# A change to a kernel

A Trainium2 kernel in raw Bass. Each change is traced through the code before it is run; then its result is given, and at the end why.

## The inputs

From the reference program:

~~~python
D_MODEL = 1024
BATCH = 1
SEQ = 512
DEPTH = 2
CTX_LEN = 256
GRID_W = 64
HEAD_DIM = 64
N_MIXERS = 4
GROUP_WIDTH = D_MODEL // N_MIXERS
GROUP_HEADS = GROUP_WIDTH // HEAD_DIM
Q_BLOCK = 128
MLA_NOPE = HEAD_DIM
MLA_ROPE = HEAD_DIM // 2
MLA_V = HEAD_DIM
MLA_KV_RANK = D_MODEL // 8
SWA_KV_HEADS = GROUP_HEADS // 2
SWA_WINDOW = 128
SWA_BLOCK = 128
NA_KH = 8
NA_KW = 16
NA_QB_W = 16
NA_KB_W = NA_QB_W + NA_KW
RET_CHUNK = 128
PEER_HEADS = 8
PEER_NKEYS = 128
PEER_EXPERTS = PEER_NKEYS * PEER_NKEYS
PEER_TOPK = 16
PEER_DKEY = 256
PEER_TOKEN_BLOCK = 128
ADA_CHUNKS = 6
ROPE_BASE = 10000.0
EPS = 1e-6
NEG_INF = -1e30
IN_SPLITS = (
    GROUP_HEADS * (MLA_NOPE + MLA_ROPE),
    MLA_KV_RANK,
    MLA_ROPE,
    GROUP_HEADS * HEAD_DIM,
    SWA_KV_HEADS * HEAD_DIM,
    SWA_KV_HEADS * HEAD_DIM,
    GROUP_WIDTH,
    GROUP_WIDTH,
    GROUP_WIDTH,
    GROUP_WIDTH,
    GROUP_WIDTH,
    GROUP_WIDTH,
    GROUP_WIDTH,
    GROUP_WIDTH,
)
def setup_inputs(seed: int = 0) -> dict:
    key = jax.random.key(seed)
    ks = jax.random.split(key, 26)
    f32 = jnp.float32
    L, D, H = DEPTH, D_MODEL, GROUP_HEADS
    nrm = lambda k, shape, s: jax.random.normal(k, shape, f32) * s
    gain = lambda k, shape: 1.0 + 0.02 * jax.random.normal(k, shape, f32)
    decay0 = jnp.asarray(np.log(2.0 ** (5 + np.arange(H)) - 1.0), f32)
    return {
        "x": nrm(ks[0], (BATCH, SEQ, D), 1.0),
        "c": nrm(ks[1], (BATCH, D), 1.0),
        "ctx": nrm(ks[2], (BATCH, CTX_LEN, D), 1.0),
        "c_ctx": nrm(ks[3], (D,), 1.0),
        "ada_w": nrm(ks[4], (L, D, ADA_CHUNKS * D), 0.5 * D ** -0.5),
        "ada_b": nrm(ks[5], (L, ADA_CHUNKS * D), 0.01),
        "norm_mix_g": gain(ks[6], (L, D)),
        "w_in": nrm(ks[7], (L, D, IN_WIDTH), D ** -0.5),
        "mla_kv_norm_g": gain(ks[8], (L, MLA_KV_RANK)),
        "mla_w_ukv": nrm(ks[9], (L, MLA_KV_RANK, H * (MLA_NOPE + MLA_V)), MLA_KV_RANK ** -0.5),
        "swa_sink": nrm(ks[10], (L, H), 0.5),
        "na_rpb": nrm(ks[11], (L, H, 2 * NA_KH - 1, 2 * NA_KW - 1), 0.1),
        "ret_decay_f": decay0 + nrm(ks[12], (L, H), 0.1),
        "ret_decay_b": decay0 + nrm(ks[13], (L, H), 0.1),
        "ret_gn_f": gain(ks[14], (L, GROUP_WIDTH)),
        "ret_gn_b": gain(ks[15], (L, GROUP_WIDTH)),
        "mix_beta": gain(ks[16], (L, D)),
        "w_out": nrm(ks[17], (L, D, D), D ** -0.5),
        "norm_ffn_g": gain(ks[18], (L, D)),
        "peer_wq": nrm(ks[19], (L, D, PEER_HEADS * PEER_DKEY), D ** -0.5),
        "peer_k1": nrm(ks[20], (L, PEER_NKEYS, PEER_DKEY // 2), (PEER_DKEY // 2) ** -0.5),
        "peer_k2": nrm(ks[21], (L, PEER_NKEYS, PEER_DKEY // 2), (PEER_DKEY // 2) ** -0.5),
        "peer_u": nrm(ks[22], (L, PEER_EXPERTS, D), D ** -0.5),
        "peer_v": nrm(ks[23], (L, PEER_EXPERTS, D), 0.5),
        "final_norm_g": gain(ks[24], (D,)),
    }
def setup_inputs(seed=0):
    import zlib
    import numpy as np
    out = dict(_drawn_inputs(seed))
    spreads = {}
    factors = {'ada_b': 2.798,
     'norm_mix_g': 4.054,
     'mla_kv_norm_g': 8.0,
     'swa_sink': 8.0,
     'na_rpb': 8.0,
     'ret_gn_f': 7.492,
     'ret_gn_b': 7.307,
     'mix_beta': 5.813,
     'norm_ffn_g': 24.704,
     'final_norm_g': 8.216}
    for name, (base, spread) in spreads.items():
        noise = np.random.default_rng([zlib.crc32(name.encode()), seed]).standard_normal(out[name].shape)
        drawn = base * np.exp(spread * noise) if base else spread * noise
        out[name] = jnp.asarray(drawn.astype(out[name].dtype))
    for name, factor in factors.items():
        out[name] = (out[name] * factor).astype(out[name].dtype)
    return out
~~~

## The kernel

This version passes the check below. Parts that the changes do not touch are left out, as marked.

~~~python
from contextlib import ExitStack
import numpy as np
import concourse.bass as bass
from concourse import mybir
F32 = mybir.dt.float32
U32 = mybir.dt.uint32
ALU = mybir.AluOpType
ACT = mybir.ActivationFunctionType
AX = mybir.AxisListType.X
P = 128
D = 1024
KD = D // P
LAYERS = 2
NCTX, NLAT = 256, 512
TILES = (NCTX + NLAT) // P
CT = NCTX // P
TOK = NCTX + NLAT
HEADS, HD = 4, 64
GW = HEADS * HD
MLA_QK = 96
GRID = 64
ROWS = NLAT // GRID
NA_PITCH = 48
IN_WIDTH = 3104
C_QCKV, C_KR, C_SWA, C_NAQK, C_NAV_RQ, C_RKV, C_GATE = 0, 512, 544, 1056, 1568, 2080, 2592
IN_CHUNKS = (C_QCKV, C_SWA, C_NAQK, C_NAV_RQ, C_RKV, C_GATE)
CH = 512
GROUP_K = 4
# ... lines 29 to 32 left out
MOD_ORDER = ("mla", "swa", "na")
MOD_PAIRS = {"mla": (0, 1, 3, 4, 6, 7, 9, 10), "swa": (0, 2, 4, 6, 8, 10), "na": (0, 2, 4, 6, 8, 10)}
MOD_KINDS = {"mla": (0, MOD_FIRST, 8), "swa": (1, 0, 6), "na": (1, 6, 6)}
MOD_MOST = 8
MOD_WIDE = 2 * (MOD_MOST - 1)
PH, NKEYS, TOPK = 8, 128, 16
SLOTS = PH * TOPK
# ... lines 40 to 44 left out
HEADS_UPFRONT = 2
HEAD_PAIRS = TOPK // 2
BLOCKS_A_PAIR = 3
# ... lines 48 to 53 stand in the diff
def col_starts():
    first = np.clip(np.arange(4) * 16 - 8, 0, GRID - 16)
    return [int(v) for v in np.minimum(first, GRID - 32)]
# ... lines 57 to 118 left out
def first_layer_counts():
    c = {}
    for value, names in (
# ... lines 122 to 133 left out
        (16 * 2, "nt rtab gt gt2"),
        (16 * 8, "small"),
# ... lines 136 to 147 stand in the diff
    return c
def ring_at(layer, i, s):
    n = SLOTS * (i + TILES * layer) + s
    return n % UVRING, 16 * (n // UVRING + 1), (n - UVRING) // BATCH + 1
def groups(layer):
    tiles = list(range((0, CT)[layer], TILES))
# ... lines 154 to 158 left out
def keys_at(n_, j):
    return query_done(n_, j) + 2
def scores_at(n_, j):
    return query_done(n_, j) + 5
def chosen_at(h):
# ... lines 164 to 169 stand in the diff
    per = [HEADS * TILES, HEADS * (TILES - CT)]
    return 3 * per[0] * layer + ("mla", "swa", "na").index(kind) * per[layer]
def nb_(which, layer):
    return 2 * TILES * layer + TILES * which
def width(spans):
    return sum(w for _, w in spans)
def build(nc, a, out):
    ctx = ExitStack()
    with ctx:
# ... lines 179 to 181 left out
        def S(name):
            if name not in sems:
                sems[name] = ctx.enter_context(nc.semaphore(name))
            return sems[name]
        xs = sb("xs", [P, TILES, D])
        hT = sb("hT", [P, KD, TOK])
        yT = sb("yT", [P, KD, TOK])
        wring = sb("wring", [P, WRING, GROUP_K, CH])
        ident = sb("ident", [P, P])
# ... lines 191 to 201 left out
        eps = ones[:, 4:5]
        stat = sb("stat", [P, 4, 8])
# ... lines 204 to 206 left out
        ps = ctx.enter_context(nc.psum_tensor("ps", [P, 8, 512], F32))
        def view(at, shape, dt=None):
            n = int(np.prod(shape))
            assert at + n <= X_WORDS, (at, shape)
            v = X[:, at:at + n]
            if dt is not None:
                v = v.bitcast(dt)
            if len(shape) == 2:
                v = v.rearrange("p (a b) -> p a b", b=shape[1])
            elif len(shape) == 3:
                v = v.rearrange("p (a b c) -> p a b c", b=shape[1], c=shape[2])
            elif len(shape) == 4:
                v = v.rearrange("p (a b c d) -> p a b c d", b=shape[1], c=shape[2], d=shape[3])
            return v
        K = 256
# ... lines 222 to 227 left out
        nq = view(42 * K, [2, TOK]); nk = view(48 * K, [2, TOK]); vn = view(54 * K, [9, GW])
# ... lines 229 to 234 left out
        rv = view(18 * K, [TILES, GW]); gate = view(24 * K, [TILES, 2 * GW])
# ... lines 236 to 238 left out
        on = view(87 * K, [3, 2 * GW]); osq = view(93 * K, [2 * GW]); gn = view(40 * K, [2 * GW])
        gates = view(0, [2, D]); hrow = view(62 * K, [2, D]); junk = view(70 * K, [D])
        mrow = view(87 * K, [2, CH]); adab = view(91 * K, [2, CH])
        ptab = sb("ptab", [P, 2 * P + 8])
        pick_wide = view(84 * K, [2, P]); ones_wide = view(85 * K, [P])
        krrow = view(69 * K, [TILES, MLA_QK])
# ... lines 245 to 250 stand in the diff
        i12f = view(86 * K + 64, [2, TOPK]); pos = view(86 * K + 96, [TOPK], U32); pab = view(86 * K + 112, [2, TOPK], U32)
        pabf = view(86 * K + 144, [2, TOPK]); sel = view(86 * K + 176, [2, TOPK]); gs = view(86 * K + 208, [2, PH])
        mod_late = (yT[:, 6, 0:CH], yT[:, 7, 0:CH])
        h2 = yT[:, :, :].rearrange("p a b -> p (a b)").rearrange("p (t d) -> p t d", d=D)
        norm_tables = ((h2[:, 0:4, :], h2[:, 4, :]), (view(44 * K, [4, D]), view(16 * K, [D])))
# ... lines 256 to 266 left out
        def by_columns(g):
            return wring[:, g % WRING, :, :].rearrange("p a b -> p (a b)").rearrange("p (k n) -> p k n", n=CH // 2)
        counts = first_layer_counts()
# ... lines 270 to 275 stand in the diff
        first_out = [0, CT]
        @block.sync
        def _(sp):
            sp.dma_start(cE, a["c"]).then_inc(S("c_in"), 16)
            done, halves = [], [0]
            def send(L, w, col, name, count, split):
                for half in range(2):
                    g = len(done)
                    if g >= WRING:
                        sp.wait_ge(S(done[g - WRING][0]), done[g - WRING][1])
                    w3 = w.rearrange("(k p) n -> p k n", p=P)
                    if split:
                        sp.dma_start(wring[:, g % WRING, :, :], w3[:, half * GROUP_K:(half + 1) * GROUP_K, col:col + CH]).then_inc(S(f"w{g % WRING}"), 16)
                    else:
                        c0 = col + half * CH // 2
                        sp.dma_start(by_columns(g), w3[:, :, c0:c0 + CH // 2]).then_inc(S(f"w{g % WRING}"), 16)
                    if split and half == 0:
                        halves[0] += 1
                        done.append(("w_half", halves[0]))
                    elif split:
                        done.append((name, B(name, L) + count))
                    else:
                        done.append((name, B(name, L) + count - (0 if half else 2)))
            send(0, a["ada_w"][0], 0, "mpp", 1, True)
            sp.dma_start(ident[:, :], a["c_ident"]).then_inc(S("id_in"), 16)
            sp.dma_start(xs[:, 0:CT, :], a["ctx"].rearrange("(t p) d -> p t d", p=P)).then_inc(S("in"), 16)
            sp.dma_start(xs[:, CT:TILES, :], a["x"].rearrange("(t p) d -> p t d", p=P)).then_inc(S("in"), 16)
            sp.dma_start(swam[:, :, :], a["c_swa"].rearrange("p (a b) -> p a b", b=P)).then_inc(S("in"), 16)
            sp.dma_start(ptab[:, :], a["c_pos"]).then_inc(S("in"), 16)
            sp.dma_start(rope16[:, :, :, :, :].rearrange("p a b c d -> p (a b c d)"), a["c_rope16"]).then_inc(S("in"), 16)
            sp.dma_start(rope32[:, :, :, :, :].rearrange("p a b c d -> p (a b c d)"), a["c_rope32"]).then_inc(S("in"), 16)
            sp.dma_start(iota[:, :], a["c_iota"]).then_inc(S("in"), 16)
            for c in range(1, MOD_FIRST):
                send(0, a["ada_w"][0], c * CH, "mpp", c + 1, True)
            for L in range(LAYERS):
# ... lines 311 to 317 stand in the diff
                    after = {1: mod[0:14], 3: mod[14:20]}
                stream += [(a["w_out"][L], c * CH, "op", (c + 1) * made, True) for c in range(2)]
                stream += [(a["peer_wq"][L], c * CH, "fq", 4 * (c + 1), False) for c in range(4)]
                for i, chunk in enumerate(stream):
# ... lines 322 to 330 stand in the diff
            sp.wait_ge(S("out"), 16 * (TILES - CT))
        @block.tensor
        def _(pe):
            wg = [0]
            def take(n=2):
                g = wg[0]
                for i in range(n):
                    pe.wait_ge(S(f"w{(g + i) % WRING}"), 16 * ((g + i) // WRING + 1))
                wg[0] += n
                return g
            def wsl(g, k, c0, c1):
                return wring[:, (g + k // GROUP_K) % WRING, k % GROUP_K, c0:c1]
            def rows_chunk(L, tiles, ready, between=None, ctx_from=0, free=None):
                for half in range(2):
                    g = take(1)
                    order = [(i, kk) for kk in range(GROUP_K) for i in range(len(tiles))]
                    if half:
                        order.sort()
                    for i, kk in order:
                        k, t = half * GROUP_K + kk, tiles[i]
                        if k == 0 and free:
                            free(t)
                        c0 = ctx_from if L == LAST and t < CT else 0
                        m = pe.matmul(ps[:, t, c0:CH], hT_or_y[0][:, k, t * P:(t + 1) * P],
                                      wring[:, g % WRING, kk, c0:CH], start=(k == 0), stop=(k == KD - 1))
                        if k == KD - 1 and t != tiles[-1]:
                            m.then_inc(ready, 1)
                    if half == 0:
                        m.then_inc(S("w_half"), 1)
                        if between:
                            between()
                m.then_inc(ready, 1)
            hT_or_y = [hT]
            for L in range(LAYERS):
# ... lines 365 to 392 left out
                def late_parts(kind, i):
# ... lines 394 to 397 left out
                    for half in range(2):
# ... lines 399 to 402 left out
                        m.then_inc(S("mpp" if half else "w_half"), 1)
                def late_sum(kind):
                    b, n_ = MOD_ORDER.index(kind), len(MOD_PAIRS[kind])
# ... lines 406 to 408 left out
                    pe.matmul(ps[0:2 * MOD_MOST, 6, :], bias_to[0:n_, :], mod_late[1][0:n_, :], start=False, stop=True).then_inc(S("bps"), 1)
                if L:
                    pe.wait_ge(S("layer"), L)
                else:
                    pe.wait_ge(S("silu"), 1)
# ... lines 414 to 420 stand in the diff
                        for k in range(KD):
                            m = pe.transpose(ps[:, 2 * (i % 2) + k // 4, (k % 4) * P:(k % 4 + 1) * P],
                                             rows(i, t)[:, k * P:(k + 1) * P], ident[:, :])
                        m.then_inc(S("n_ht"), 1)
                norm_transposes(0, range(TILES), lambda i, t: hrow[:, i % 2, :])
                pe.wait_ge(S("n_hT"), nb_(0, L) + TILES)
# ... lines 427 to 494 left out
                def attention(kind):
                    ab = att_base(kind, L)
                    items = attention_items(kind, L)
                    N = len(items)
# ... lines 499 to 586 left out
                for b in range(4):
# ... lines 588 to 594 left out
                    m.then_inc(S("c3"), 1)
                pe.wait_ge(S("c3e"), B("c3e", L) + 4)
                for v in range(9):
                    if v >= 2:
                        pe.wait_ge(S("vne"), B("vne", L) + v - 1)
                    first = v * P if v < CT else NCTX + HD * (v - CT)
                    for b in range(2):
                        m = pe.transpose(ps[:, 6 + v % 2, b * P:(b + 1) * P], pr[:, b, first:first + P], ident[:, :])
# ... lines 603 to 611 stand in the diff
                        for b in range(2):
                            m = pe.transpose(ps[:, 6 + t % 2, b * P:(b + 1) * P], rkr[:, t, b * P:(b + 1) * P], ident[:, :])
# ... lines 614 to 620 stand in the diff
                    if t >= lo:
                        pe.wait_ge(S("c5e"), B("c5e", L) + t - lo + 1)
                    for b in range(2):
# ... lines 624 to 712 left out
                def query(group, n_, j, k):
                    c0, N, at = group[0] * P, len(group) * P, later_cols(n_, j)
# ... lines 715 to 725 left out
                def key_scores(group, n_, j):
                    pe.wait_ge(S("fqe"), B("fqe", L) + 2 * PH * n_ + j + 1)
                    if n_ or j >= 2:
                        pe.wait_ge(S("fse"), B("fse", L) + 2 * PH * n_ + j - 1)
# ... lines 730 to 733 left out
                for j in range(2 * HEADS_UPFRONT):
                    for k in range(KD):
                        query(first, 0, j, k)
                    if j == 1:
                        pe.wait_ge(S("nse"), B("nse", L) + 2 * HEADS_UPFRONT)
                    if 1 <= j < 3:
                        key_scores(first, 0, j - 1)
# ... lines 741 to 746 stand in the diff
                        pe.wait_ge(S("evac"), B("evac", L) + i)
                    for q in range(SLOTS // BATCH):
                        s = q * BATCH
                        pe.wait_ge(S("dg"), B("dg", L) + SLOTS // BATCH * i + q + 1)
                        for h in range(2):
                            v0 = uvr[:, ring_at(L, i, s)[0], D + 512 * h:D + 512 * h + 512]
                            v1 = uvr[:, ring_at(L, i, s + 1)[0], D + 512 * h:D + 512 * h + 512]
                            ends = dict(start=(s == 0), stop=(s == SLOTS - 2))
                            pe.matmul(ps[0:HD, h, :], dg(slice(0, HD), s), v0[0:HD], **ends)
                            pe.matmul(ps[HD:P, 2 + h, :], dg(slice(HD, P), s), v0[HD:P], **ends)
# ... lines 757 to 762 stand in the diff
                        if i == 0:
                            for j in range(2 * HEADS_UPFRONT, 2 * PH):
# ... lines 765 to 776 left out
        def _(act):
# ... lines 778 to 780 left out
            def last_squares(t):
                i = t - CT
                act.wait_ge(S("xf"), B("xf", LAST) + (i + 1 if t == TILES - 1 else TILES - 1 - CT))
                nc.scalar.activation(gjunk, xs[:, t, :], ACT.Square, accum_out=stat[:, 0, t:t + 1]).then_inc(S("fsq"), 1)
                act.wait_ge(S("fsq"), i + 1)
                nc.scalar.activation(stat[:, 1, t:t + 1], stat[:, 0, t:t + 1], ACT.Sqrt, scale=1.0 / D, bias=eps[:, 0:1]).then_inc(S("frt"), 1)
            for L in range(LAYERS):
# ... lines 788 to 794 left out
                def load_late_bias(kind):
                    M, c, n_ = MOD_KINDS[kind]
# ... lines 797 to 808 left out
                def late_rows(kind):
                    b = MOD_ORDER.index(kind)
                    M, c, n_ = MOD_KINDS[kind]
                    act.wait_ge(S("mpp"), B("mpp", M) + c + n_)
                    if b:
                        act.wait_ge(S("bst"), 32 * b)
                    nc.scalar.activation(mod_late[0], ps[:, 6, :], ACT.Copy).then_inc(S("bpc"), 1)
                def late_out(kind):
                    b = MOD_ORDER.index(kind)
                    M, c, n_ = MOD_KINDS[kind]
# ... lines 819 to 821 left out
                    nc.scalar.activation(mod_late[0][0:2 * MOD_MOST, :], ps[0:2 * MOD_MOST, 6, :], ACT.Copy).then_inc(S("brow"), 1)
                    act.wait_ge(S("brow"), b + 1)
                    for s in range(2):
# ... lines 825 to 831 stand in the diff
                        act.wait_ge(S("n_sq"), nb_(tag, L) + i + 1)
                        nc.scalar.activation(stat[:, 1, t:t + 1], stat[:, 0, t:t + 1], ACT.Sqrt, scale=1.0 / D, bias=eps[:, 0:1]).then_inc(S("n_rt"), 1)
                def load_tables(M, tag):
                    act.wait_ge(S("bst"), 32 * (3 if M else 1))
                    tabs, gain = norm_tables[tag]
                    for s in range(2):
                        for w, c in ((0, 3 * tag + 1), (1, 3 * tag)):
                            act.dma_start(tabs[:, 2 * s + w, :], mods[M, s:s + 1, c * D:(c + 1) * D].partition_broadcast(P).rearrange("a b c -> a (b c)")).then_inc(S("n_tab"), 16)
                    g = a["norm_ffn_g"] if tag else a["norm_mix_g"]
                    act.dma_start(gain, g[M:M + 1, :].partition_broadcast(P).rearrange("a b c -> a (b c)")).then_inc(S("n_tab"), 16)
                if L == 0:
                    load_bias(0)
                    load_bias(1)
                    act.dma_start(norm_tables[0][1], a["norm_mix_g"][0:1, :].partition_broadcast(P).rearrange("a b c -> a (b c)")).then_inc(S("n_tab"), 16)
# ... lines 846 to 849 left out
                    squares(0, range(TILES))
                    head_rows(2)
# ... lines 852 to 858 stand in the diff
                                             ps[:, b:b + 2, :].rearrange("p a (k q) -> p (a k) q", q=P), ACT.Copy).then_inc(S("n_hT"), 1)
                if L:
# ... lines 861 to 867 left out
                nc.scalar.activation(kr_cols, ps[0:32, 6:8, :].rearrange("p a b -> p (a b)")[:, 0:TOK], ACT.Copy).then_inc(S("krx"), 1)
                act.wait_ge(S("krp"), B("krp", L) + 1)
                act.wait_ge(S("krz"), B("krz", L) + 1)
                nc.scalar.activation(krrow[:, :, HD:MLA_QK], ps[:, 7, TOK - CH:TOK - CH + 6 * 32].rearrange("p (t q) -> p t q", q=32), ACT.Copy).then_inc(S("kre"), 1)
                def q_out(t):
                    act.wait_ge(S("qt"), B("qt", L) + t - lo + 1)
                    nc.scalar.activation(qm[0:MLA_QK, :, t * P:(t + 1) * P],
                                         ps[0:MLA_QK, 6 + t % 2, :].rearrange("p (h q) -> p h q", q=P), ACT.Copy).then_inc(S("qe"), 1)
# ... lines 876 to 909 left out
                def attention(kind):
                    ab = att_base(kind, L)
                    items = attention_items(kind, L)
                    N = len(items)
                    def y_out(p):
# ... lines 915 to 918 left out
                        dst = yT[:, kb, t * P:(t + 1) * P]
                        if kind == "na" and t >= CT:
                            s0 = 2 * (t - CT)
                            dst = yT[:, kb, NCTX:TOK].rearrange("p (r s c) -> p s r c", r=ROWS, c=8)[:, s0:s0 + 2]
                            src = src.rearrange("p (s r c) -> p s r c", s=2, c=8)
                        nc.scalar.activation(dst, src, ACT.Copy, scale=beta[:, kb:kb + 1]).then_inc(S("a_ye"), 1)
                    for i in range(N + 4):
                        if i < N:
# ... lines 927 to 933 left out
                            nc.scalar.activation(pr3[:, i % 3, 0:w], ps[:, 2 * (i % 2):2 * (i % 2) + 2, :].rearrange("p a b -> p (a b)")[:, 0:w],
                                                 ACT.Exp, scale=MLA_SCALE if kind == "mla" else 1.0,
                                                 bias=att[:, 1, c:c + 1], accum_out=att[:, 2, c:c + 1]).then_inc(S("a_exp"), 1)
# ... lines 937 to 952 left out
                for b in range(4):
                    act.wait_ge(S("c2"), B("c2", L) + b + 1)
                    dst, s = (nq, 0.125) if b < 2 else (nk, 1.0)
# ... lines 956 to 959 left out
                for b in range(4):
                    act.wait_ge(S("c3"), B("c3", L) + b + 1)
                    if b < 2:
                        nc.scalar.activation(by_strip(pr[:, b, NCTX:TOK]), ps[:, b, :].rearrange("p (r s c) -> p r s c", r=ROWS, c=8), ACT.Copy)
                        nc.scalar.activation(pr[:, b, 0:NCTX], ps[:, 4 + b, 0:NCTX], ACT.Copy).then_inc(S("c3e"), 1)
                    else:
                        m = nc.scalar.activation(rq[:, b - 2, NCTX:TOK], ps[:, b, :], ACT.Copy)
                        if lo == 0:
                            m = nc.scalar.activation(rq[:, b - 2, 0:NCTX], ps[:, 4 + b, 0:NCTX], ACT.Copy)
                        m.then_inc(S("c3e"), 1)
                for v in range(9):
# ... lines 971 to 978 stand in the diff
                act.wait_ge(S("dabs"), B("dabs", L) + 1)
                nc.scalar.activation(rsm[:, 12:24], rsm[:, 0:12], ACT.Exp, scale=-1.0).then_inc(S("dex"), 1)
                act.wait_ge(S("dex"), B("dex", L) + 1)
                nc.scalar.activation(rsm[:, 24:36], rsm[:, 12:24], ACT.Ln, bias=1.0).then_inc(S("dln"), 1)
                act.wait_ge(S("lg"), B("lg", L) + 1)
                nc.scalar.activation(rsm[:, 56:64], rsm[:, 48:56], ACT.Exp).then_inc(S("kd8"), 1)
                nc.scalar.activation(rsm[:, 0:4], rsm[:, 44:48], ACT.Exp, scale=float(P)).then_inc(S("cd"), 1)
                act.wait_ge(S("rtab"), B("rtab", L) + 32)
                for d in range(2):
                    for h in range(HEADS):
                        c = 36 + 4 * d + h
                        nc.scalar.activation(dt_[:, d, h, :], rtab[:, d, :], ACT.Exp, scale=rsm[:, c:c + 1]).then_inc(S("dt"), 1)
                for b in range(2):
                    for d in range(2):
                        c = 44 + 2 * b + d
                        nc.scalar.activation(qdt[:, b, d, :], ptab[:, d * P:(d + 1) * P], ACT.Exp, scale=rsm[:, c:c + 1]).then_inc(S("qdt"), 1)
                for t in range(TILES):
# ... lines 996 to 1003 stand in the diff
                    if j < len(tiles):
                        act.wait_ge(S("oc"), B("oc", L) + j + 1)
                        if j:
                            act.wait_ge(S("gv"), B("gv", L) + j)
                        nc.scalar.activation(osq, on[:, j % 3, :], ACT.Square).then_inc(S("osq"), 1)
                    if 1 <= j <= len(tiles):
                        act.wait_ge(S("gv"), B("gv", L) + j)
                        nc.scalar.activation(rsm[:, 20:28], rsm[:, 12:20], ACT.Sqrt, scale=1.0 / HD, bias=eps[:, 0:1]).then_inc(S("gr"), 1)
# ... lines 1012 to 1017 left out
                for s in range(2):
                    act.dma_start(gates[:, s, :], mods[L, s:s + 1, 2 * D:3 * D].partition_broadcast(P).rearrange("a b c -> a (b c)")).then_inc(S("gt"), 16)
# ... lines 1020 to 1043 left out
                def load_scores(i, h):
                    n_ = 1 if i >= len(first) else 0
# ... lines 1046 to 1071 left out
                def load_gate(s):
                    act.dma_start(gtab, mods[L, s:s + 1, 5 * D:6 * D].partition_broadcast(P).rearrange("a b (c d) -> a (b c) d", d=NCTX)).then_inc(S("gt2"), 16)
                if L < LAST:
                    load_gate(0)
# ... lines 1076 to 1081 stand in the diff
                        for s in range(q * BATCH, (q + 1) * BATCH):
                            act.wait_ge(S("dot"), B("dot", L) + SLOTS * i + s + 1)
                            nc.scalar.activation(agel[:, s:s + 1], adot[:, s:s + 1], ACT.Gelu).then_inc(S("gel"), 1)
# ... lines 1085 to 1101 left out
                        i_, h = i + (q // HEAD_PAIRS + 2) // PH, (q // HEAD_PAIRS + 2) % PH
                        if q % HEAD_PAIRS == CHOOSE_AT + 2 and 0 < i_ < len(tiles):
                            exp_head(i_, h)
# ... lines 1105 to 1117 stand in the diff
                    nc.scalar.activation(x2[HD:P], ps[0:HD, 2:4, :], ACT.Copy).then_inc(S("fold"), 1)
                for i in range(len(tiles)):
# ... lines 1120 to 1122 left out
        def _(v):
# ... lines 1124 to 1131 left out
            v.tensor_tensor(cT[:, :, MOD_WIDE:MOD_WIDE + 2], cE, cX, ALU.mult).then_inc(S("silu"), 1)
# ... lines 1133 to 1156 left out
            for L in range(LAYERS):
# ... lines 1158 to 1160 left out
                def scale_tables(M, tag):
                    v.wait_ge(S("n_tab"), 16 * 5 * (2 * M + tag) + 16)
                    tabs, gain = norm_tables[tag]
                    for s in range(2):
                        m = v.scalar_tensor_tensor(tabs[:, 2 * s, :], tabs[:, 2 * s, :], 1.0, gain, ALU.add, ALU.mult)
                    m.then_inc(S("n_scale"), 1)
                def norm(tag, tiles, rows, free, some=None):
                    v.wait_ge(S("n_scale"), 2 * L + tag + 1)
                    tabs, gain = norm_tables[tag]
                    for i, t in list(enumerate(tiles))[some or slice(None)]:
                        s = 0 if t < CT else 1
                        r = rows(i, t)
                        v.wait_ge(S("n_rt"), nb_(tag, L) + i + 1)
                        link(v.reciprocal(stat[:, 2, t:t + 1], stat[:, 1, t:t + 1]))
                        if free and i >= 2:
                            v.wait_ge(S("n_ht"), nb_(tag, L) + i - 1)
                        link(v.scalar_tensor_tensor(r, xs[:, t, :], stat[:, 2, t:t + 1], tabs[:, 2 * s, :], ALU.mult, ALU.mult))
# ... lines 1178 to 1184 stand in the diff
                    v.tensor_tensor(tmp[2], x1, sin, ALU.mult)
                    link(v.tensor_tensor(tmp[3], x2, cos, ALU.mult))
                    v.tensor_tensor(x1, tmp[0], tmp[1], ALU.subtract)
                    return v.tensor_tensor(x2, tmp[2], tmp[3], ALU.add)
                v.wait_ge(S("n_hT"), nb_(0, L) + TILES)
# ... lines 1190 to 1195 left out
                for t in range(TILES):
                    v.wait_ge(S("ckr"), B("ckr", L) + t + 1)
                    v.tensor_tensor_reduce(ckjunk, ckv[:, t, :], ckv[:, t, :], 1.0, 0.0, ALU.mult, ALU.add, stat[:, 0, t:t + 1]).then_inc(S("cks"), 1)
# ... lines 1199 to 1221 left out
                def attention(kind):
                    ab = att_base(kind, L)
                    items = attention_items(kind, L)
                    N = len(items)
# ... lines 1226 to 1269 left out
                v.tensor_tensor(rsm[:, 48:56], rsm[:, 36:44], ptab[:, 2 * P:2 * P + 8], ALU.mult).then_inc(S("lg"), 1)
                for i in range(8):
                    d, h = i // 4, i % 4
                    v.wait_ge(S("dt"), B("dt", L) + i + 1)
                    v.tensor_tensor(dt_[:, d, h, :], dt_[:, d, h, :], rtab[:, 2 + d, :], ALU.mult).then_inc(S("dtm"), 1)
                for i in range(4):
                    b, d = i // 2, i % 2
                    v.wait_ge(S("qdt"), B("qdt", L) + i + 1)
                    v.tensor_tensor(qd[:, b, d, lo * P:TOK].rearrange("p (t q) -> p t q", q=P), rq[:, b, lo * P:TOK].rearrange("p (t q) -> p t q", q=P),
# ... lines 1279 to 1286 stand in the diff
                    m.then_inc(S("kd"), 1)
                link(v.memset(st, 0.0))
# ... lines 1289 to 1301 left out
                for j in range(n + 3):
# ... lines 1303 to 1323 left out
                    if j >= 3:
# ... lines 1325 to 1330 left out
                        v.tensor_tensor(o, o, rsm[:, 28:36].unsqueeze(2).to_broadcast([P, 8, HD]), ALU.mult).then_inc(S("rm"), 1)
                    if 2 <= j <= n + 1:
                        q = j - 2
                        v.wait_ge(S("osq"), B("osq", L) + q + 1)
# ... lines 1335 to 1341 stand in the diff
                        s = 0 if t < CT else 1
                        q = c * len(tiles) + i
                        v.tensor_tensor(hrow[:, q % 2, 0:CH], ps[:, t, :], gates[:, s, c * CH:(c + 1) * CH], ALU.mult).then_inc(S("og"), 1)
                        v.wait_ge(S("og"), B("og", L) + q + 1)
                        v.tensor_tensor(xs[:, t, c * CH:(c + 1) * CH], xs[:, t, c * CH:(c + 1) * CH], hrow[:, q % 2, 0:CH], ALU.add).then_inc(S("xo"), 1)
# ... lines 1347 to 1406 left out
                    v.tensor_copy(scn[:, j // 2, j % 2, :], ps[:, 6 + j % 2, 0:P]).then_inc(S("nse"), 1)
# ... lines 1408 to 1423 left out
                NQ = SLOTS // BATCH
                def evacuate(i):
                    v.wait_ge(S("em"), B("em", L) + NQ * (i + 1))
# ... lines 1427 to 1429 left out
                def accumulate(i):
# ... lines 1431 to 1434 left out
                    link(v.tensor_tensor(gjunk, gjunk, h2[:, t, :], ALU.add))
                    g4 = gjunk.rearrange("p (a b) -> p a b", b=NCTX)
                    v.tensor_tensor(g4, g4, gtab, ALU.mult).then_inc(S("xa"), 1)
# ... lines 1438 to 1443 stand in the diff
                    for q in range(NQ):
                        for s_ in range(q * BATCH, (q + 1) * BATCH):
# ... lines 1446 to 1454 left out
                        v.tensor_tensor(adot[:, both], agel[:, both], gstage[:, both], ALU.mult).then_inc(S("wt"), 1)
                        if s_ >= DGRING:
                            v.wait_ge(S("em"), B("em", L) + NQ * i + (s_ - DGRING) // 2 + 1)
                        v.wait_ge(S("wt"), B("wt", L) + NQ * i + q + 1)
# ... lines 1459 to 1483 left out
                        if 0 < i_ < len(tiles) and 0 <= part:
                            if part == 0:
                                v.wait_ge(S(f"sl{h % 2}"), B(f"sl{h % 2}", L) + 16 * (PH // 2 * (i_ - 1) + h // 2 + 1))
# ... lines 1487 to 1489 left out
                                indices(i_, h)
                                head_gates_out(h)
# ... lines 1492 to 1499 stand in the diff
                                last_norm(t_)
                for i, t in enumerate(tiles[:-1]):
# ... lines 1502 to 1505 left out
                v.sem_inc(S("layer"), 1)
            last_norm(TILES - 1)
        @block.gpsimd
        def _(g):
            for L in range(LAYERS):
                n = f"_{L}"
                lo = first_out[L]
                if L:
                    g.wait_ge(S("layer"), L)
# ... lines 1515 to 1576 left out
    L = LAYERS
# ... lines 1578 to 1610 left out
~~~

## The check

Each version is built for the chip and then run in the instruction-level simulator with its race detector on. The run must end, and the outputs must be finite and agree with the reference within bounds. A version can fail by a data race, a semaphore race, a deadlock, NaN or inf, wrong values, a read of memory that it has not written, or a refusal by the build. The simulator fills memory that was never written with NaN and refuses most reads of bytes that still belong to an earlier tile.

## Change 1, to the kernel above

~~~diff
--- before.py
+++ after.py
@@ -48,6 +48,11 @@
 CHOOSE_AT = 5
 REST_PAIRS = 52
 LAST_TABLES_AT = 8
+NEXT_TABLES_AT, NEXT_SCALE_AT = 4, 12
+AHEAD_TILES = TILES - 1
+AHEAD = [("rkv", t) for t in range(AHEAD_TILES)] + [("gate", t) for t in range(CT, AHEAD_TILES)]
+AHEAD_AT = 26
+AHEAD_BLOCKS = 2
 UVRING = 9
 DGRING = 8
 BATCH = 2
@@ -136,12 +141,14 @@
         (TILES - CT, "rope rop2"),
         (CT + 7, "vne vnt"),
         (16 * ADA_CHUNKS // 2, "ms0 ms1 ab0 ab1"),
-        (2 * 16 * PH, "sd0 sd1"),
+        (2 * 16 * PH + 16 * len(AHEAD), "sd0"),
+        (2 * 16 * PH, "sd1"),
         (16 * PH // 2 * (TILES - 1), "sl0 sl1"),
         (TILES * SLOTS, "dot gel"),
         (TILES * SLOTS // BATCH, "em dg wt"),
         (TILES, "fold evac"),
-        (2 * HEADS_UPFRONT, "nq nqe ns nse"),
+        (2 * HEADS_UPFRONT + len(AHEAD), "nq nqe"),
+        (2 * HEADS_UPFRONT, "ns nse"),
     ):
         for name in names.split():
             c[name] = value
@@ -164,6 +171,12 @@
     return scores_at(0, 2 * h + 1) + 2
 def later_cols(n_, j):
     return P if n_ == 0 and j < 2 * HEADS_UPFRONT else 0
+def made_late(layer):
+    return list(range(AHEAD_TILES if layer else 0, TILES))
+def next_norm_at(t):
+    return NEXT_SCALE_AT + 1 + 2 * t
+def ahead_done_at(n):
+    return AHEAD_AT + KD * (n + 1) // AHEAD_BLOCKS
 def rows_early(layer):
     return 3 if groups(layer)[1] else TILES - CT
 def att_base(kind, layer):
@@ -245,6 +258,7 @@
         rsm = sb("rsm", [P, 64])
         uvr = view(0, [UVRING, 2 * D])
         qTb = view(72 * K, [2, NLAT]); stage = view(76 * K, [2, NLAT])
+        nrow = view(72 * K, [2, D]); spill = view(72 * K, [4, CH])
         scn = view(80 * K, [2, 2, NKEYS])
         tk = view(82 * K, [2, NKEYS]); cand = view(83 * K, [TOPK, TOPK]); cand2 = view(84 * K, [TOPK * TOPK])
         oh = view(85 * K, [TOPK, TOPK]); v12 = view(86 * K, [2, TOPK]); i12 = view(86 * K + 32, [2, TOPK], U32)
@@ -270,6 +284,7 @@
         def B(name, layer):
             return counts[name] if layer else 0
         scores_d = nc.dram_tensor("scores", (TILES, P, 2 * PH, NKEYS), F32, kind="Internal").ap()
+        ahead_d = nc.dram_tensor("ahead", (len(AHEAD), P, CH), F32, kind="Internal").ap()
         mods = nc.dram_tensor("mods", (LAYERS, 2, 6 * D), F32, kind="Internal").ap()
         block = ctx.enter_context(nc.Block())
         LAST = LAYERS - 1
@@ -311,7 +326,7 @@
                 made = TILES - first_out[L]
                 stream = [(a["w_in"][L], col, name, count, split) for col, name, count, split in (
                     (C_QCKV, "c0", TILES, True), (C_SWA, "c1", TILES, True), (C_NAQK, "c2", 4, False),
-                    (C_NAV_RQ, "c3", 4, False), (C_RKV, "c4", TILES, True), (C_GATE, "c5", made, True))]
+                    (C_NAV_RQ, "c3", 4, False), (C_RKV, "c4", len(made_late(L)), True), (C_GATE, "c5", made if L == 0 else 1, True))]
                 after = {}
                 if L < LAST:
                     mod = [(M, a["ada_w"][M], c * CH, "mpp", c + 1, True) for M, c in MOD_LATE]
@@ -322,9 +337,19 @@
                     send(L, *chunk)
                     for m in after.get(i, ()):
                         send(*m)
+                    if L and i == 3:
+                        sp.wait_ge(S("sd0"), B("sd0", L))
+                        sp.wait_ge(S("a_o"), att_base("na", L) // 2)
+                        for dst, n0, n1, c0, c1 in ((rkr[:, 0:AHEAD_TILES, :], 0, AHEAD_TILES, 0, GW),
+                                                    (rv[:, 0:AHEAD_TILES, :], 0, AHEAD_TILES, GW, 2 * GW),
+                                                    (gate[:, CT:AHEAD_TILES, :], AHEAD_TILES, len(AHEAD), 0, 2 * GW)):
+                            sp.dma_start(dst, ahead_d[n0:n1, :, c0:c1].rearrange("t p n -> p t n")).then_inc(S("gt"), 16)
                 lo = first_out[L]
                 for c in range(4 if groups(L)[1] else 0):
                     send(L, a["peer_wq"][L], c * CH, "fq", 2 * PH + 4 * (c + 1), False)
+                if L < LAST:
+                    send(L, a["w_in"][L + 1], C_RKV, "nq", 2 * HEADS_UPFRONT + AHEAD_TILES, True)
+                    send(L, a["w_in"][L + 1], C_GATE, "nq", 2 * HEADS_UPFRONT + len(AHEAD), True)
             for t in range(TILES - CT):
                 sp.wait_ge(S("fin"), t + 1)
                 sp.dma_start(out[t * P:(t + 1) * P, :], xs[:, CT + t, :]).then_inc(S("out"), 16)
@@ -414,7 +439,7 @@
                     head_modulation()
                     pe.wait_ge(S("in"), 16 * 7)
                 def norm_transposes(tag, tiles, rows):
-                    for i, t in enumerate(tiles):
+                    for i, t in list(enumerate(tiles))[AHEAD_TILES if L else 0:]:
                         pe.wait_ge(S("n_h"), nb_(tag, L) + i + 1)
                         if i >= 2:
                             pe.wait_ge(S("n_hT"), nb_(tag, L) + i - 1)
@@ -603,9 +628,11 @@
                     m.then_inc(S("vnt"), 1)
                 pe.wait_ge(S("vne"), B("vne", L) + 9)
                 attention("na")
-                rows_chunk(L, range(TILES), S("c4"))
+                rows_chunk(L, made_late(L), S("c4"))
                 def turn_keys():
-                    pe.wait_ge(S("c4e"), B("c4e", L) + TILES)
+                    if L:
+                        pe.wait_ge(S("gt"), B("gt", L) + 16 * 3)
+                    pe.wait_ge(S("c4e"), B("c4e", L) + len(made_late(L)))
                     for t in range(TILES):
                         if t >= 2:
                             pe.wait_ge(S("rke"), B("rke", L) + t - 1)
@@ -614,7 +641,8 @@
                         m.then_inc(S("rkt"), 1)
                 tiles = list(range(lo, TILES))
                 n = len(tiles)
-                rows_chunk(L, tiles, S("c5"), turn_keys, free=lambda t: pe.wait_ge(S("c4e"), B("c4e", L) + t + 1))
+                late = made_late(L)
+                rows_chunk(L, late, S("c5"), turn_keys, free=lambda t: pe.wait_ge(S("c4e"), B("c4e", L) + t - late[0] + 1))
                 pe.wait_ge(S("rke"), B("rke", L) + TILES)
                 for t in range(TILES):
                     pe.wait_ge(S("kd"), B("kd", L) + t + 1)
@@ -741,6 +769,29 @@
                 for i in range(early, len(tiles)):
                     turn_row(i)
                 pe.wait_ge(S("n_hT"), nb_(1, L) + len(tiles))
+                def next_row(t):
+                    pe.wait_ge(S("n_h"), nb_(0, L + 1) + t + 1)
+                    if t >= 2:
+                        pe.wait_ge(S("n_hT"), nb_(0, L + 1) + t - 1)
+                    for k in range(KD):
+                        m = pe.transpose(ps[:, 4 + 2 * (t % 2) + k // 4, (k % 4) * P:(k % 4 + 1) * P], nrow[:, t % 2, k * P:(k + 1) * P], ident[:, :])
+                    m.then_inc(S("n_ht"), 1)
+                wa = [None]
+                def next_product(n_, k):
+                    kind, t = AHEAD[n_]
+                    if k == 0 and n_ == 0:
+                        pe.wait_ge(S("n_hT"), nb_(0, L + 1) + AHEAD_TILES)
+                    if k == 0 and t == (0 if kind == "rkv" else CT):
+                        wa[0] = take(1)
+                    if k == GROUP_K and t == (0 if kind == "rkv" else CT):
+                        take(1)
+                    if k == 0 and n_ >= 4:
+                        pe.wait_ge(S("nqe"), B("nqe", L) + 2 * HEADS_UPFRONT + n_ - 3)
+                    m = pe.matmul(ps[:, 4 + n_ % 4, :], hT[:, k, t * P:(t + 1) * P], wsl(wa[0], k, 0, CH), start=(k == 0), stop=(k == KD - 1))
+                    if k == GROUP_K - 1 and t == AHEAD_TILES - 1:
+                        m.then_inc(S("w_half"), 1)
+                    if k == KD - 1:
+                        m.then_inc(S("nq"), 1)
                 for i in range(len(tiles)):
                     if i:
                         pe.wait_ge(S("fold"), B("fold", L) + i)
@@ -757,6 +808,13 @@
                             pe.matmul(ps[HD:P, h, :], dg(slice(0, HD), s + 1), v1[0:HD], **ends)
                             m = pe.matmul(ps[0:HD, 2 + h, :], dg(slice(HD, P), s + 1), v1[HD:P], **ends)
                         m.then_inc(S("em"), 1)
+                        if L < LAST and i == len(tiles) - 1:
+                            for t in range(AHEAD_TILES):
+                                if next_norm_at(t) + 2 == q:
+                                    next_row(t)
+                            for b in range(AHEAD_BLOCKS * (q - AHEAD_AT), min(KD * len(AHEAD), AHEAD_BLOCKS * (q - AHEAD_AT + 1))):
+                                if b >= 0:
+                                    next_product(b // KD, b % KD)
                         blocks = KD * 2 * PH
                         if i == 0 and 1 <= q <= 2:
                             key_scores(first, 0, q + 1)
@@ -825,7 +883,7 @@
                         act.dma_start(mods[M, s, c * CH:(c + n_) * CH].rearrange("(c n) -> c n", n=CH), mod_late[0][MOD_MOST * s:MOD_MOST * s + n_, :]).then_inc(S("bst"), 16)
                 def squares(tag, tiles):
                     act.wait_ge(S("silu"), 1)
-                    for i, t in enumerate(tiles):
+                    for i, t in list(enumerate(tiles))[AHEAD_TILES if L and not tag else 0:]:
                         if tag:
                             act.wait_ge(S("xo"), B("xo", L) + len(tiles) + i + 1)
                         nc.scalar.activation(junk, xs[:, t, :], ACT.Square, accum_out=stat[:, 0, t:t + 1]).then_inc(S("n_sq"), 1)
@@ -852,7 +910,7 @@
                     head_shift(1)
                     head_rows(3)
                 def norm(tag, tiles):
-                    for i, t in enumerate(tiles):
+                    for i, t in list(enumerate(tiles))[AHEAD_TILES if L else 0:]:
                         act.wait_ge(S("n_ht"), nb_(tag, L) + i + 1)
                         b = 2 * (i % 2)
                         nc.scalar.activation(hT[:, :, t * P:(t + 1) * P],
@@ -971,8 +1029,8 @@
                     act.wait_ge(S("vnt"), B("vnt", L) + v + 1)
                     nc.scalar.activation(vn[:, v, :], ps[:, 6 + v % 2, 0:GW], ACT.Copy).then_inc(S("vne"), 1)
                 attention("na")
-                for t in range(TILES):
-                    act.wait_ge(S("c4"), B("c4", L) + t + 1)
+                for i, t in enumerate(made_late(L)):
+                    act.wait_ge(S("c4"), B("c4", L) + i + 1)
                     nc.scalar.activation(rkr[:, t, :], ps[:, t, 0:GW], ACT.Copy, scale=0.125)
                     nc.scalar.activation(rv[:, t, :], ps[:, t, GW:2 * GW], ACT.Copy).then_inc(S("c4e"), 1)
                 dec = smallw[:, 4:16]
@@ -996,8 +1054,12 @@
                     act.wait_ge(S("rkt"), B("rkt", L) + t + 1)
                     nc.scalar.activation(rk[:, :, t * P:(t + 1) * P], ps[:, 6 + t % 2, 0:2 * P].rearrange("p (b q) -> p b q", q=P), ACT.Copy).then_inc(S("rke"), 1)
                 for i, t in enumerate(tiles):
-                    act.wait_ge(S("c5"), B("c5", L) + i + 1)
-                    nc.scalar.activation(gate[:, t, :], ps[:, t, :], ACT.Silu).then_inc(S("c5e"), 1)
+                    if L and t < AHEAD_TILES:
+                        act.wait_ge(S("gt"), B("gt", L) + 16 * 3)
+                        nc.scalar.activation(gate[:, t, :], gate[:, t, :], ACT.Silu).then_inc(S("c5e"), 1)
+                    else:
+                        act.wait_ge(S("c5"), B("c5", L) + (1 if L else i + 1))
+                        nc.scalar.activation(gate[:, t, :], ps[:, t, :], ACT.Silu).then_inc(S("c5e"), 1)
                 if L < LAST:
                     act.wait_ge(S("bst"), 32 * len(MOD_ORDER))
                 for j in range(len(tiles) + 4):
@@ -1076,6 +1138,18 @@
                 else:
                     load_gate(1)
                     act.dma_start(final_gain, a["final_norm_g"].partition_broadcast(P).rearrange("a b (c d) -> a (b c) d", d=NCTX)).then_inc(S("gt2"), 16)
+                def keep_ahead(n_):
+                    act.wait_ge(S("nq"), B("nq", L) + 2 * HEADS_UPFRONT + n_ + 1)
+                    if n_ >= 4:
+                        act.wait_ge(S("sd0"), B("sd0", L) + 16 * (2 * PH + n_ - 3))
+                    if AHEAD[n_][0] == "rkv":
+                        nc.scalar.activation(spill[:, n_ % 4, 0:GW], ps[:, 4 + n_ % 4, 0:GW], ACT.Copy, scale=0.125)
+                        m = nc.scalar.activation(spill[:, n_ % 4, GW:2 * GW], ps[:, 4 + n_ % 4, GW:2 * GW], ACT.Copy)
+                    else:
+                        m = nc.scalar.activation(spill[:, n_ % 4, :], ps[:, 4 + n_ % 4, :], ACT.Copy)
+                    m.then_inc(S("nqe"), 1)
+                    act.wait_ge(S("nqe"), B("nqe", L) + 2 * HEADS_UPFRONT + n_ + 1)
+                    act.dma_start(ahead_d[n_, :, :], spill[:, n_ % 4, :]).then_inc(S("sd0"), 16)
                 def expert_gelus(i, ahead):
                     with_rest = rest and i == len(first) - 1
                     for q in range(SLOTS // BATCH):
@@ -1105,13 +1179,27 @@
                         if L < LAST and i == CT and q == LAST_TABLES_AT:
                             act.wait_ge(S("xf"), B("xf", L) + CT)
                             load_gate(1)
-                        if not ahead and q == LAST_TABLES_AT:
+                        if not ahead and L == LAST and q == LAST_TABLES_AT:
                             act.wait_ge(S("xf"), B("xf", L) + i)
-                            if L < LAST:
+                            for t in range(CT, TILES - 1):
+                                last_squares(t)
+                        if not ahead and L < LAST:
+                            if q == NEXT_TABLES_AT:
+                                act.wait_ge(S("xf"), B("xf", L) + i)
                                 load_tables(L + 1, 0)
-                            else:
-                                for t in range(CT, TILES - 1):
-                                    last_squares(t)
+                            for t in range(AHEAD_TILES):
+                                if q == NEXT_TABLES_AT + 1 + t:
+                                    nc.scalar.activation(ps[:, 4:6, :].rearrange("p a b -> p (a b)"), xs[:, t, :], ACT.Square, accum_out=stat[:, 0, t:t + 1]).then_inc(S("n_sq"), 1)
+                                    act.wait_ge(S("n_sq"), nb_(0, L + 1) + t + 1)
+                                if q == NEXT_TABLES_AT + 1 + AHEAD_TILES:
+                                    nc.scalar.activation(stat[:, 1, t:t + 1], stat[:, 0, t:t + 1], ACT.Sqrt, scale=1.0 / D, bias=eps[:, 0:1]).then_inc(S("n_rt"), 1)
+                                if q == next_norm_at(t) + 3:
+                                    act.wait_ge(S("n_ht"), nb_(0, L + 1) + t + 1)
+                                    b = 4 + 2 * (t % 2)
+                                    nc.scalar.activation(hT[:, :, t * P:(t + 1) * P], ps[:, b:b + 2, :].rearrange("p a (k q) -> p (a k) q", q=P), ACT.Copy).then_inc(S("n_hT"), 1)
+                            for n_ in range(len(AHEAD)):
+                                if q == ahead_done_at(n_):
+                                    keep_ahead(n_)
                     act.wait_ge(S("em"), B("em", L) + (SLOTS // BATCH) * (i + 1))
                     x2 = h2[:, i + lo, :].rearrange("p (a b) -> p a b", b=CH)
                     nc.scalar.activation(x2[0:HD], ps[HD:P, 0:2, :], ACT.Copy)
@@ -1178,7 +1266,7 @@
                         v.tensor_tensor(r, r, tabs[:, 2 * s + 1, :], ALU.add).then_inc(S("n_h"), 1)
                 if L == 0:
                     v.wait_ge(S("in"), 16 * 7)
-                norm(0, range(TILES), lambda i, t: hrow[:, i % 2, :], True)
+                norm(0, range(TILES), lambda i, t: hrow[:, i % 2, :], True, slice(AHEAD_TILES if L else 0, TILES))
                 def rope(x1, x2, cos, sin, tmp):
                     v.tensor_tensor(tmp[0], x1, cos, ALU.mult)
                     v.tensor_tensor(tmp[1], x2, sin, ALU.mult)
@@ -1279,8 +1367,11 @@
                                     qdt[:, b, d, :].unsqueeze(1).to_broadcast([P, TILES - lo, P]), ALU.mult).then_inc(S("qd"), 1)
                 v.wait_ge(S("kd8"), B("kd8", L) + 1)
                 v.wait_ge(S("rtab"), B("rtab", L) + 32)
+                if L:
+                    v.wait_ge(S("gt"), B("gt", L) + 16 * 3)
                 for t in range(TILES):
-                    v.wait_ge(S("c4e"), B("c4e", L) + t + 1)
+                    if t >= made_late(L)[0]:
+                        v.wait_ge(S("c4e"), B("c4e", L) + t - made_late(L)[0] + 1)
                     for d in range(2):
                         m = v.tensor_tensor(kd[:, t, d, :].rearrange("p (h e) -> p h e", e=HD), rkr[:, t, :].rearrange("p (h e) -> p h e", e=HD),
                                             rsm[:, 56 + 4 * d:60 + 4 * d].unsqueeze(2).to_broadcast([P, HEADS, HD]), ALU.mult)
@@ -1335,7 +1426,7 @@
                         v.reduce_sum(rsm[:, 12:20], osq.rearrange("p (g e) -> p g e", e=HD), AX).then_inc(S("gv"), 1)
                 scale_tables(L, 1)
                 under = 3 - lo
-                v.wait_ge(S("gt"), B("gt", L) + 32)
+                v.wait_ge(S("gt"), B("gt", L) + 32 + (16 * 3 if L else 0))
                 for c in range(2):
                     for i, t in enumerate(tiles):
                         v.wait_ge(S("op"), B("op", L) + c * len(tiles) + i + 1)
@@ -1438,6 +1529,16 @@
                     v.wait_ge(S("xa"), B("xa", L) + i + 1)
                     v.tensor_tensor(xs[:, t, :], xs[:, t, :], gjunk, ALU.add).then_inc(S("xf"), 1)
                     v.wait_ge(S("xf"), B("xf", L) + i + 1)
+                def next_norm(t):
+                    tabs, s = norm_tables[0][0], 0 if t < CT else 1
+                    r = nrow[:, t % 2, :]
+                    v.wait_ge(S("n_scale"), 2 * (L + 1) + 1)
+                    v.wait_ge(S("n_rt"), nb_(0, L + 1) + t + 1)
+                    link(v.reciprocal(stat[:, 2, t:t + 1], stat[:, 1, t:t + 1]))
+                    if t >= 2:
+                        v.wait_ge(S("n_ht"), nb_(0, L + 1) + t - 1)
+                    link(v.scalar_tensor_tensor(r, xs[:, t, :], stat[:, 2, t:t + 1], tabs[:, 2 * s, :], ALU.mult, ALU.mult))
+                    v.tensor_tensor(r, r, tabs[:, 2 * s + 1, :], ALU.add).then_inc(S("n_h"), 1)
                 def tile_body(i, s, ahead, last_one=False):
                     t = i + lo
                     with_rest = rest and i == len(first) - 1
@@ -1492,8 +1593,12 @@
                         i_, h = i + (q // HEAD_PAIRS + 1) // PH, (q // HEAD_PAIRS + 1) % PH
                         if q % HEAD_PAIRS == 0 and 0 < i_ < len(tiles):
                             head_gates_in(i_, h)
-                        if last_one and L < LAST and q == NQ // 2:
-                            scale_tables(L + 1, 0)
+                        if last_one and L < LAST:
+                            if q == NEXT_SCALE_AT:
+                                scale_tables(L + 1, 0)
+                            for t_ in range(AHEAD_TILES):
+                                if q == next_norm_at(t_):
+                                    next_norm(t_)
                         if last_one and L == LAST and q == NQ // 2:
                             v.wait_ge(S("gt2"), B("gt2", L) + 32)
                             for t_ in range(CT, TILES - 1):
~~~

### Trace

1. Hunks in order.
- Constants: `AHEAD_TILES` = 5; `AHEAD` = 5 rkv (t 0-4) + 3 gate (t 2-4) = 8 entries.
- Counts: `sd0` becomes 256 + 128 = 384, `nq nqe` become 12, `sd1` 256, `ns nse` 4.
- Helpers: `made_late(1)` = [5]; `next_norm_at(t)` = 13 + 2t; `ahead_done_at(n)` = 26 + 4(n+1).
- Views `nrow` and `spill`, both X words 72K to 80K; DRAM `ahead_d`.
- SP: shorter c4/c5 counts, a reload into `rkr`, `rv`, `gate` on `gt`, and two early weight chunks.
- PE: sliced transposes, shorter c4/c5, `next_row`, `next_product` on banks 4-7.
- ACT: sliced squares/norm, Silu in place, `keep_ahead`, early tables, squares into banks 4-5.
- V: sliced norm, `gt` waits, `next_norm`, earlier `scale_tables`.

2. Weight ring. SP sends C_RKV with `"nq"`, 4 + 5 = 9, and C_GATE with 12. PE takes half 0 at n_=0, k=0 and half 1 at k=4; the gate chunk does likewise at n_=5. `w_half` fires at k=3 of t=4, which is n_=4 and n_=7, after every first-half read of the chunk. `nq` reaches 9 after n_=4 and 12 after n_=7. TensorE matmuls complete in program order, so both releases follow the reads. Closed by `m.then_inc(S("nq"), 1)`.

3. Does the last tile's schedule hang? ACT squares t=0..4 at q=5..9 and takes the roots at q=10. V `next_norm(0)` is at q=13, PE `next_row(0)` at q=15, ACT's copy to `hT` at q=16. V `next_norm(2)` at q=17 needs `n_ht` from PE q=15, which needs dg of q=15, already made. PE at q=19 needs `n_hT` from ACT q=16. The last copy is ACT q=24; `next_product(0,0)` is PE q=26. Product n ends at PE q = 29 + 4n and `keep_ahead(n)` is at 30 + 4n; n=7 is at 58, below 64. Each wait points to a lower q. The one unseen place is where V runs `accumulate(4)` relative to ACT's `xf` wait, now at q=4; those lines are left out.

4. Tables. `load_tables(1, 0)` overwrites h2 tiles 0-4. The wait `xf >= B + 5` means V has finished those five tiles, and tile 5 is outside `h2[:, 0:5]`. `n_scale` reaches 3 at q=12, matching `2 * (L + 1) + 1`. Closed.

5. Norm counts into layer 1. `nb_(0,1)` = 12; the early part adds 13 to 17, and layer 1's slice does i=5, giving 18. PE then waits `nb_(0, L) + TILES` = 18. Question: do the ACT `norm` and PE `norm_transposes` slices, which ignore `tag`, spoil tag 1 in layer 1, whose 4 tiles would slice to nothing? The printed PE tag-1 path goes through `turn_row(i)`, and the printed call is `norm_transposes(0, ...)`. The rest of the tag-1 code is left out, so no fault is shown.

6. PSUM banks 4-7 in the last tile. ACT's squares write banks 4 and 5, fp32, a legal ScalarE output. `next_row` comes after `n_h`, hence after `n_rt` and the squares. `next_product` starts after `n_hT >= 17`, so the transposes have been read. Product n reuses bank 4 + n%4 after `nqe >= 4 + n - 3`: for n=4 that is 5, the increment of `keep_ahead(0)`. The expert matmuls use banks 0-3. Closed.

7. `nrow` to `spill`. ACT's first spill write waits `nq >= 5`; PE reached that only after `n_hT`, after all transposes read `nrow`. Closed by the `nq` wait.

8. Spill slot reuse. `keep_ahead(n_)` writes `spill[:, n_ % 4]`, waits for the copy, then does `act.dma_start(ahead_d[n_, :, :], spill[:, n_ % 4, :]).then_inc(S("sd0"), 16)`. Trips n=0..3 wait for no DMA, so four stores may be outstanding on the one semaphore. At n=4 the guard is `act.wait_ge(S("sd0"), B("sd0", L) + 16 * (2 * PH + n_ - 3))` = 256 + 16 = 272. It is meant to say that store 0 has finished reading slot 0.

9. Can other increments meet 272? Stores 0, 1, 2 and 3 each give 16 unit increments to `sd0`. The Trainium skill's page on DMA states that completion is not FIFO per issuing engine, that a DMA's 16 is made of increments from engines finishing independently, and that with two DMAs in flight on one semaphore such a wait can pass before the earlier one has landed. So where two stores are open, 8 increments from one and 8 from the other satisfy a wait for 16 more. ACT can then overwrite a slot under a pending read. At n=5 the wait is 288, with stores 1-4 possibly open; at n=7 it is 320, with stores 3-6 open.

10. Does anything else order store 0 before stores 1 to 3? Between them ACT waits on `nq`, `nqe`, `dot` and the like, none of which waits for store 0. Four values of q separate issues, which makes the early finish likely in time but is no ordering. The printed code elsewhere gives one semaphore per slot: `w{g % WRING}`, `sl{h % 2}`, `sd0`/`sd1`. Four spill slots on `sd0` alone break that, so this suspicion stays open as a finding.

11. Reload. SP's `sd0 >= 384` counts all 16 + 8 layer-0 stores, a full total, so `ahead_d` is complete before the read. The three loads put 48 on `gt`; PE, ACT and V wait for B + 48, all three. ACT's two `gates` loads on `gt` are issued after ACT's own B + 48 wait, so they cannot fill that count; V later waits for 80. The destinations are guarded by `a_o >= 104 // 2` = 52; whether na's buffers overlap `rkr`, `rv` or `gate` depends on views left out.

12. Layer 1 consumers. c4 makes tile 5 only, `c4e` = B + 1; c5 likewise, `free` waits `5 - 5 + 1`. Keys were stored already scaled by 0.125, gates raw, with Silu later in place; `c5e` still counts four. Values agree with the old route.

13. Weighing. The ring, banks, counts and values close. The fault met first is the intermediate `sd0` wait at n=4, which increments of four unordered stores can meet; an overwrite of `spill` would only follow from it. Doubt remains whether the detector takes stores of one queue as ordered. The forecast is a semaphore race on `sd0`.

Verdict before the run: it fails with a semaphore race (chance of passing: 29 in 100).

### Result

The version failed with a semaphore race.

~~~text
SemaphoreRace: Activation (I-13368) waits for semaphore $117 sd0 >= 288, which can be met by Activation (I-13281) (incremented it to 288) and also by Activation (I-13347) (incremented it to 336): on hardware the wait may pass after either.
~~~

## Trying a fix

Steps 8 and 9: 288 is the guard of `keep_ahead(5)`, meant for store 1 (I-13281); store 4 (I-13347, to 336) can also fill it. Waiting for every issued store needs no new semaphore. Stores still reading `spill` when layer 1 reuses X need a final wait.

~~~diff
--- before.py
+++ after.py
@@ -1142,5 +1142,5 @@
                     act.wait_ge(S("nq"), B("nq", L) + 2 * HEADS_UPFRONT + n_ + 1)
                     if n_ >= 4:
-                        act.wait_ge(S("sd0"), B("sd0", L) + 16 * (2 * PH + n_ - 3))
+                        act.wait_ge(S("sd0"), B("sd0", L) + 16 * (2 * PH + n_))
                     if AHEAD[n_][0] == "rkv":
                         nc.scalar.activation(spill[:, n_ % 4, 0:GW], ps[:, 4 + n_ % 4, 0:GW], ACT.Copy, scale=0.125)
@@ -1201,4 +1201,6 @@
                                 if q == ahead_done_at(n_):
                                     keep_ahead(n_)
+                            if q == SLOTS // BATCH - 1:
+                                act.wait_ge(S("sd0"), B("sd0", L) + 16 * (2 * PH + len(AHEAD)))
                     act.wait_ge(S("em"), B("em", L) + (SLOTS // BATCH) * (i + 1))
                     x2 = h2[:, i + lo, :].rearrange("p (a b) -> p a b", b=CH)
~~~

At n_ = 4 to 7 the waits become 320, 336, 352 and 368, each the sum of all increments issued so far, so no uncounted store can meet them. The wait for 384 at q = 63 ends the stores before `fold` and layer 1's reuse of X. Each store is issued before its wait, so no deadlock follows. The risk is a fault that this race hid, in left-out buffer views or in the reload under na attention. Chance of passing: 66 in 100.

The patched version passed the check.

The run confirms that both waits together pass the check; the patched version was not run on a chip, and neither hunk was tested alone. The waits cure the race but order more than needed: from n_ = 4 each copy into `spill` waits for the store just issued, not for the one issued four earlier. From there on no two of these stores are in flight together, while stores 0 to 3 still can be. A semaphore per slot would let up to four be in flight throughout.

## Why change 1 failed

For a wait for at least a count, an increment that it did not count is safe when it is ordered after the wait or after the increments that the wait counted. Here it is ordered after neither. The Trainium skill's DMA page gives the ground: completion is not FIFO per issuing engine, hence one semaphore per in-flight slot.

Before the change these lines did not exist: `sd0` ended layer 0 at 256, with no `spill` stores on it. With the failing version a chip could overwrite a slot still being read and store wrong rows; not run.

The trace in hindsight. The forecast of the trace was right. Steps 8 and 9 decided it.

Step 13 is false in "The fault met first is the intermediate `sd0` wait at n=4": the reported wait is >= 288, which is n_=5. Why 272 at n_=4 was not reported, no output shows.

The result answers step 13's doubt for the pair it reports: a later store from the same issuing engine was not taken as ordered after the earlier one.

The trace missed a hazard. `junk` spans X words 70K to 74K, so it overlaps slot 0 of `spill`, and layer 1's `squares` writes it, while no printed ACT line before it waits for all of store 4. The patched version waits for 384 at q = 63 of the last tile, ahead of `fold`. No run showed this hazard as a fault.

Steps 3, 5 and 11 left points on unprinted lines; the patched version keeps those parts and passes.

To carry over. When a change puts DMAs from several rotating buffer slots on one semaphore, check for each intermediate wait that every DMA it does not count is ordered after the wait, or after the increments that it counts. Check too that every later writer of the overlaid bytes waits for the last stores.
